# A change to a kernel

A Trainium2 kernel in Tile. Each change is traced through the code before it is run; then its result is given, and at the end why.

## The inputs

From the reference program:

~~~python
D_MODEL = 2048
BATCH = 1
SEQ = 512
DEPTH = 1
D_HGRN = D_MODEL // 2
HGRN_HEAD_DIM = 128
HGRN_HEADS = D_HGRN // HGRN_HEAD_DIM
D_CONV = D_MODEL - D_HGRN
D_MIX = D_HGRN + D_CONV
CONV_WIDTH = 3
CHUNK = 64
D_FF = -(-8 * D_MODEL // (3 * 256)) * 256
EPS = 1e-6
SPLIT_SIZES = (D_HGRN, D_HGRN, D_HGRN, D_HGRN, D_HGRN, D_CONV, D_CONV, D_CONV)
D_IN_PROJ = sum(SPLIT_SIZES)
SPLIT_OFFSETS = [int(o) for o in np.cumsum(SPLIT_SIZES)[:-1]]
kernel_name = "bidir_hgrn2_shortconv_hybrid"
_drawn_inputs = setup_inputs
def setup_inputs(seed: int = 0) -> dict:
    key = jax.random.key(seed)
    ks = jax.random.split(key, 12)
    f32 = jnp.float32
    nrm = lambda k, shape, fan_in: jax.random.normal(k, shape, f32) * (fan_in ** -0.5)
    return {
        "x": jax.random.normal(ks[0], (BATCH, SEQ, D_MODEL), f32),
        "attn_norm_w": 1.0 + 0.02 * jax.random.normal(ks[1], (DEPTH, D_MODEL), f32),
        "w_in": nrm(ks[2], (DEPTH, D_MODEL, D_IN_PROJ), D_MODEL),
        "lb_fwd": 0.1 * jax.random.normal(ks[3], (DEPTH, D_HGRN), f32),
        "lb_bwd": 0.1 * jax.random.normal(ks[4], (DEPTH, D_HGRN), f32),
        "hgrn_norm_w": 1.0 + 0.02 * jax.random.normal(ks[5], (DEPTH, D_HGRN), f32),
        "conv_w": nrm(ks[6], (DEPTH, CONV_WIDTH, D_CONV), CONV_WIDTH),
        "w_out": nrm(ks[7], (DEPTH, D_MIX, D_MODEL), D_MIX),
        "ffn_norm_w": 1.0 + 0.02 * jax.random.normal(ks[8], (DEPTH, D_MODEL), f32),
        "w_gate_up": nrm(ks[9], (DEPTH, D_MODEL, 2 * D_FF), D_MODEL),
        "w_down": nrm(ks[10], (DEPTH, D_FF, D_MODEL), D_FF),
        "final_norm_w": 1.0 + 0.02 * jax.random.normal(ks[11], (D_MODEL,), f32),
    }
def setup_inputs(seed=0):
    import zlib
    import numpy as np
    out = dict(_drawn_inputs(seed))
    spreads = {}
    factors = {'hgrn_norm_w': 7.588, 'ffn_norm_w': 4.744, 'final_norm_w': 2.903}
    for name, (base, spread) in spreads.items():
        noise = np.random.default_rng([zlib.crc32(name.encode()), seed]).standard_normal(out[name].shape)
        drawn = base * np.exp(spread * noise) if base else spread * noise
        out[name] = __import__('jax').numpy.asarray(drawn.astype(out[name].dtype))
    for name, factor in factors.items():
        out[name] = (out[name] * factor).astype(out[name].dtype)
    return out
~~~

## The kernel

This version passes the check below.

~~~python
import math
from contextlib import ExitStack
import concourse.bass as bass
import concourse.tile as tile
from concourse import mybir
F32 = mybir.dt.float32
F32R = mybir.dt.float32r
I32 = mybir.dt.int32
AF = mybir.ActivationFunctionType
ALU = mybir.AluOpType
PSUM = bass.MemoryType.PSUM
DRAM = bass.MemoryType.DRAM
P = 128
T = 512
DM = 2048
KT = DM // P
NH = 8
NCV = 8
WORK, WORK2 = 2, 1
CG = 3
DFF = 5632
FT = DFF // P
EPS = 1e-6
H = T // 2
QW = 8 * P
NJ = [8, 8, 6]
PDELAY, PRATE = 4, 4
PLAIN = [(), (1, 2, 4), (), ()]
RAWB, HLB = 4, 5
SPN, TPN, HPN = 39, 9, 19
C_ATT, C_LBF, C_LBB, C_HN, C_CV, C_FFN, C_FIN = 0, 16, 24, 32, 40, 64, 80
NSM = 96
def vap(t, off, dims):
    a = t[:]
    return bass.AP(a.tensor, a.offset + off, [list(a.ap[0])] + [list(d) for d in dims])
class K:
    def __init__(self, ctx, tc):
        self.tc, self.nc, self.ctx = tc, tc.nc, ctx
        self.n = 0
        self.const = self.pool(ctx, "const", 1)
        self.wp = self.pool(ctx, "wp", 3)
        self.dp = self.pool(ctx, "dp", 1, DRAM)
    def pool(self, ctx, name, bufs, space=None, **kw):
        if space is not None:
            kw["space"] = space
        return ctx.enter_context(self.tc.tile_pool(name=name, bufs=bufs, **kw))
    def nm(self, s):
        self.n += 1
        return f"{s}_{self.n}"
    def slot(self, dt=F32, pool=None):
        return (pool or self.tp).tile([P, T], dt, tag="s", name=self.nm("s"))
    def bank(self, tag):
        return self.ps.tile([P, T], F32, tag=tag, name=self.nm(tag), bufs=self.banks[tag])
    def constants(self, small):
        nc = self.nc
        c = self.const
        self.mhalf = c.tile([P, 4], F32, name="mhalf")
        nc.vector.memset(self.mhalf, -0.5)
        warm = c.tile([P, 4], F32, name="warm")
        nc.scalar.activation(warm, self.mhalf, AF.Sigmoid)
        self.sm = c.tile([P, NSM], F32, name="sm")
        nc.scalar.dma_start(out=self.sm, in_=small)
        self.ones = c.tile([P, P], F32, name="ones")
        nc.gpsimd.memset(self.ones, 1.0)
        self.ident = c.tile([P, P], F32, name="ident")
        self.block_diag(self.ident, 1)
    def block_diag(self, e, B):
        nc = self.nc
        n = P // B
        nc.gpsimd.affine_select(e, self.ones, [[-B, n], [0, B]], ALU.is_ge, 0.0, 0, 1)
        nc.gpsimd.affine_select(e, e, [[B, n], [0, B]], ALU.is_ge, 0.0, B - 1, -1)
    def rec_constants(self):
        nc, pool = self.nc, self.const
        self.masks = self.dp.tile([7, P, P], I32, name="masks")
        prev = self.ident
        for lb in range(7):
            if lb < 6:
                e = self.slot()[:, :P]
                self.block_diag(e, 2 << lb)
            else:
                e = self.ones
            m = self.slot(I32)[:, :P]
            nc.vector.tensor_tensor(out=m, in0=e, in1=prev, op=ALU.subtract)
            nc.sync.dma_start(out=self.masks[lb], in_=m)
            prev = e
        tmp = self.slot()
        d, base, ex, rs = [tmp[:, i * 16:(i + 1) * 16] for i in range(4)]
        lb = self.sm[:, C_LBF:C_LBF + 16]
        nc.vector.tensor_tensor(out=d, in0=lb, in1=lb, op=ALU.subtract)
        nc.vector.memset(base, math.e)
        nc.gpsimd.tensor_tensor(out=ex, in0=base, in1=d, op=ALU.pow)
        nc.vector.reciprocal(out=rs, in_=ex)
        nc.vector.tensor_tensor(out=ex, in0=ex, in1=rs, op=ALU.mult)
        self.lb = pool.tile([P, 16], F32, name="lb")
        nc.vector.tensor_tensor(out=self.lb, in0=ex, in1=ex, op=ALU.subtract)
        self.omlb = pool.tile([P, 16], F32, name="omlb")
        nc.vector.tensor_scalar(out=self.omlb, in0=self.lb, scalar1=-1.0, scalar2=1.0,
                                op0=ALU.mult, op1=ALU.add)
    def sub(self, out, a, b):
        self.nc.vector.tensor_tensor(out=out, in0=a, in1=b, op=ALU.subtract)
    def add(self, out, a, b):
        self.nc.vector.tensor_tensor(out=out, in0=a, in1=b, op=ALU.add)
    def mul(self, out, a, b):
        self.nc.vector.tensor_tensor(out=out, in0=a, in1=b, op=ALU.mult)
    def split(self, hi, lo, src):
        self.nc.scalar.copy(hi, src)
        self.sub(lo, src, hi.bitcast(F32))
    def split_scaled(self, hi, lo, src, w):
        self.nc.scalar.activation(hi, src, AF.Copy, scale=w)
        self.nc.vector.scalar_tensor_tensor(out=lo, in0=src, scalar=w, in1=hi.bitcast(F32),
                                            op0=ALU.mult, op1=ALU.subtract)
    def hl(self, src, w=None, pool=None):
        pool = pool or self.sp
        hi, lo = self.slot(F32R, pool), self.slot(F32R, pool)
        if w is None:
            self.split(hi, lo, src)
        else:
            self.split_scaled(hi, lo, src, w)
        return hi, lo
    def load(self, dram, n=DM, pieces=1):
        raw = self.wp.tile([P, DM], F32, tag="raw", name=self.nm("raw"), bufs=RAWB)
        c = n // pieces
        for i in range(pieces):
            s = slice(i * c, (i + 1) * c)
            self.nc.sync.dma_start(out=raw[:, s], in_=dram[:, s])
        return raw
    def wsplit(self, src, n=QW, pieces=1):
        hi = self.wp.tile([P, QW], F32R, tag="hi", name=self.nm("hi"), bufs=HLB)
        lo = self.wp.tile([P, QW], F32R, tag="lo", name=self.nm("lo"), bufs=HLB)
        c = n // pieces
        for i in range(pieces):
            s = slice(i * c, (i + 1) * c)
            self.split(hi[:, s], lo[:, s], src[:, s])
        return hi, lo
    def weights(self, dram, n=DM, pieces=1):
        raw = self.load(dram, n, pieces)
        p = max(1, pieces * QW // n)
        return [self.wsplit(raw[:, c:min(c + QW, n)], min(QW, n - c), p) for c in range(0, n, QW)]
    def mm3(self, out, ahi, alo, bhi, blo, start, stop, **kw):
        mm = self.nc.tensor.matmul
        mm(out, ahi, bhi, start=start, stop=False, **kw)
        mm(out, ahi, blo, start=False, stop=False, **kw)
        mm(out, alo, bhi, start=False, stop=stop, **kw)
    def gemm(self, ws, act, tick=None):
        ps = self.bank("g")
        n = len(act)
        for i, (k, (ah, al)) in enumerate(act):
            hi, lo = ws[k // 8]
            s = slice((k % 8) * P, (k % 8 + 1) * P)
            self.mm3(ps, hi[:, s], lo[:, s], ah, al, i == 0, i == n - 1)
            if tick:
                tick()
        return ps
    def rstd_steps(self, sq, n, tn=T, plus=None, keep=None, over=None, fill=lambda n: None):
        nc = self.nc
        g = tn // P
        ps = self.bank("m")
        for i in range(g):
            nc.tensor.matmul(ps[:, i:i + 1], sq[:, i * P:(i + 1) * P], self.ones[:, 0:1],
                             start=True, stop=True)
        ms = self.const.tile([P, 4], F32, tag="rs_ms", name=self.nm("ms"), bufs=2)
        fill(3)
        if keep is not None:
            nc.vector.tensor_copy(out=keep, in_=ps[:, :g])
        if plus is not None:
            self.add(ms, ps[:, :g], plus)
        nc.vector.tensor_scalar(out=ms[:, :g], in0=ps[:, :g] if plus is None else ms, scalar1=1.0 / n, scalar2=EPS,
                                op0=ALU.mult, op1=ALU.add)
        rc = self.const.tile([P, 4], F32, tag="rs_rc", name=self.nm("rc"), bufs=2)
        nc.gpsimd.tensor_tensor(out=rc[:, :g], in0=ms[:, :g], in1=self.mhalf[:, :g], op=ALU.pow)
        if over is not None:
            nc.vector.reciprocal(out=ms[:, :g], in_=over[:, :g])
            self.mul(rc[:, :g], rc[:, :g], ms[:, :g])
        fill(2)
        diag = self.slot()
        nc.vector.tensor_tensor(
            out=vap(diag, 0, [[P, g], [1, P]]), in0=vap(self.ident, 0, [[0, g], [1, P]]),
            in1=vap(rc, 0, [[1, g], [0, P]]), op=ALU.mult)
        yield
        pb = self.bank("m")
        nc.tensor.matmul(pb[:, :tn], self.ones, diag[:, :tn], start=True, stop=True)
        yield rc, pb
    def stationary(self, Kt, B):
        kc = self.slot()
        self.nc.scalar.copy(vap(kc, 0, [[2 * B, T // (2 * B)], [B, 2], [1, B]]),
                            vap(Kt, 0, [[2 * B, T // (2 * B)], [T + B, 2], [1, B]]))
        return kc
    def recurrence(self, q, Kt, T1, V, res):
        nc = self.nc
        rp = self.rp
        Qt = rp.tile([P, 2, T], F32, tag="Q", name=self.nm("Q"))
        self.mul(Qt[:, 0, :], q, T1[:, 1, :])
        self.mul(Qt[:, 1, :], q, T1[:, 0, :])
        A = rp.tile([P, 4, T], F32, tag="A", name=self.nm("A"))
        kd = self.slot()
        self.add(kd, Kt[:, 0, :], Kt[:, 1, :])
        self.mul(kd, kd, q)
        kc = self.stationary(Kt, 1)
        yield
        yield
        dc = self.bank("m")
        for g in range(4):
            nc.tensor.matmul(dc[:, g:g + 1], kd[:, g * P:(g + 1) * P], self.ones[:, 0:1],
                             start=True, stop=True)
        Ad = vap(A, 0, [[T + P, 4], [1, P]])
        self.mul(Ad, vap(self.ident, 0, [[0, 4], [1, P]]), vap(dc, 0, [[1, 4], [0, P]]))
        Tl, n = T1, T
        for lb in range(9):
            B = 1 << lb
            if B < P:
                ps = self.bank("r")
                for g in range(4):
                    dims = [[2 * B, P // (2 * B)], [T + B, 2], [1, B]]
                    nc.tensor.matmul(ps[:, g * P:(g + 1) * P], kc[:, g * P:(g + 1) * P],
                                     vap(Qt, g * P, dims), start=True, stop=True)
            elif B == P:
                ps = self.bank("r")
                for g in range(4):
                    d = g % 2
                    t = g ^ 1
                    nc.tensor.matmul(ps[:, g * P:(g + 1) * P], Kt[:, d, g * P:(g + 1) * P],
                                     Qt[:, 1 - d, t * P:(t + 1) * P], start=True, stop=True)
            else:
                for d in range(2):
                    ps = self.bank("r")
                    tq = 256 * (1 - d)
                    for j in range(2):
                        s = 2 * d + j
                        nc.tensor.matmul(ps[:, j * 256:(j + 1) * 256],
                                         Kt[:, d, s * P:(s + 1) * P],
                                         Qt[:, 1 - d, tq:tq + 256], start=True, stop=True)
                    nc.scalar.copy(A[:, 2 * d:2 * d + 2, tq:tq + 256],
                                   vap(ps, 0, [[256, 2], [1, 256]]))
                break
            np_ = T // (2 * B)
            kap = vap(Kt, 0, [[T + B, 2], [2 * B, np_], [1, B]])
            self.mul(kap, kap, vap(Tl, 1, [[n - 1, 2], [2, np_], [0, B]]))
            if 2 * B < P:
                kc = self.stationary(Kt, 2 * B)
            qb = vap(Qt, 0, [[2 * B, np_], [1, B]])
            self.mul(qb, qb, vap(Tl, n + 1, [[2, np_], [0, B]]))
            qf = vap(Qt, T + B, [[2 * B, np_], [1, B]])
            self.mul(qf, qf, vap(Tl, 0, [[2, np_], [0, B]]))
            if B < P:
                Tn = rp.tile([P, 2, n // 2], F32, tag=f"T{n // 2}", name=self.nm("T"))
                self.mul(Tn, vap(Tl, 0, [[n, 2], [2, n // 2]]), vap(Tl, 1, [[n, 2], [2, n // 2]]))
                Tl, n = Tn, n // 2
                nc.vector.copy_predicated(Ad, vap(self.masks, lb * P, [[0, 4], [1, P]]),
                                          vap(ps, 0, [[P, 4], [1, P]]))
            else:
                nc.scalar.copy(vap(A, P, [[1280, 2], [384, 2], [1, P]]),
                               vap(ps, 0, [[256, 2], [128, 2], [1, P]]))
            yield
        yield
        po = self.bank("r")
        for s in range(4):
            nc.tensor.matmul(po, V(s), A[:, s, :], start=(s == 0), stop=(s == 3))
        res.append(po)
def body(tc, xT, small, wi, wp, wo, wg, wd, out):
    with ExitStack() as ctx:
        k = K(ctx, tc)
        k.constants(small)
        k.sp = k.pool(ctx, "sp", SPN)
        k.tp = k.pool(ctx, "tp", TPN)
        k.ps = k.pool(ctx, "ps", 1, PSUM)
        k.banks = {"g": 4, "r": 3, "m": 1}
        x1d = k.dp.tile([KT, P, T], F32, name="x1d")
        fd = k.dp.tile([4, 8, P, T], F32, name="fd")
        md = k.dp.tile([KT, P, T], F32, name="md")
        gd = k.dp.tile([NH, P, T], F32, name="gd")
        zd = k.dp.tile([3, P, T], F32, name="zd")
        vd = k.dp.tile([8, P, 256], F32, name="vd")
        hfd = k.dp.tile([3, 8, 7, P, T], F32, name="hfd")
        E = mybir.EngineType
        by_hand = {E.PE, E.DVE, E.Activation}
        k.R = k.slot(pool=k.sp)
        k.rk = k.const.tile([P, 4], F32, name="rk")
        k.rec_constants()
        k.xsum = k.const.tile([P, 4], F32, name="xsum")
        k.ssum = k.slot(pool=k.sp)
        with ExitStack() as hctx:
            k.hp = k.pool(hctx, "hp0", HPN)
            with tc.manual_schedule(engines=by_hand):
                hT, F, rest = start(k, xT, wi, wp, vd, zd)
                ws, zs = stream(k, hT, F, rest, xT, wp, gd, md, zd)
        with tc.manual_schedule(engines={E.PE}):
            mhl = heads(k, ctx, hT, ws, zs, wi, wp, gd, vd, md)
        forms, rho = out_proj(k, xT, mhl, wo, x1d, fd)
        with tc.manual_schedule(engines=by_hand):
            ffn(k, forms, fd, rho, wg, wd, hfd, x1d, out)
def start(k, xT, wi, wp, vd, zd):
    nc = k.nc
    col = lambda i: k.sm[:, i:i + 1]
    neg = k.const.tile([P, 8], F32, name="neg")
    nc.vector.tensor_scalar_mul(out=neg, in0=k.sm[:, C_ATT + 8:C_ATT + 16], scalar1=-1.0)
    hT, F = {}, {}
    order = [j + 4 * i for i in (0, 2, 1, 3) for j in range(4)]
    def forms(j, xa, xb):
        w = col(C_ATT + 8 + j)
        stt = nc.vector.scalar_tensor_tensor
        b11, b12, b21, b22 = xa[:, :H], xa[:, H:], xb[:, :H], xb[:, H:]
        nc.scalar.activation(xa, xa, AF.Copy, scale=col(C_ATT + j))
        yield
        k.sub(b11, b12, b11)
        stt(out=b22, in0=b22, scalar=neg[:, j:j + 1], in1=b11, op0=ALU.mult, op1=ALU.add)
        stt(out=b21, in0=b21, scalar=w, in1=b22, op0=ALU.mult, op1=ALU.add)
        yield
        todo = []
        for i, (name, src) in enumerate((("t1", b11), ("t2", b22), ("t4", b21))):
            f = k.slot(F32R, k.sp if 3 * j + i < 5 else k.hp)
            nc.scalar.copy(f[:, :H], src)
            F[name, j] = f[:, :H], f[:, H:]
            todo.append((f[:, H:], src, f[:, :H].bitcast(F32)))
        yield
        for t in todo:
            k.sub(*t)
    later = []
    def work(n):
        for _ in range(n):
            if later:
                if next(later[0], "end") == "end":
                    later.pop(0)
    raw = [[k.wp.tile([P, DM], F32, tag="raw", name=k.nm("raw"), bufs=RAWB) for _ in range(2)]
           for _ in range(2)]
    pss = [[k.bank(t) for t in "gggg"], [k.bank(t) for t in "rrrm"]]
    xs = {}
    for n, kt in enumerate(order):
        x = xs[kt] = k.slot(pool=k.hp if kt % 8 < 6 else None)
        nc.sync.dma_start(out=x, in_=xT[kt])
        if kt % 2 == 0:
            j = kt // 2
            s = slice((j % 4) * T, (j % 4 + 1) * T)
            d = slice((j % 2) * T, (j % 2 + 1) * T)
            for i in range(2):
                nc.sync.dma_start(out=raw[i][j // 4][:, s], in_=wi[i, j // 4, :, s])
        if kt % 4 == 0:
            w = [[k.wp.tile([P, QW], F32R, tag=t, name=k.nm(t), bufs=HLB) for t in ("hi", "lo")]
                 for _ in range(2)]
        hT[kt] = k.hl(x, col(C_ATT + kt))
        if kt % 2 == 0:
            for i in range(2):
                k.split(w[i][0][:, d], w[i][1][:, d], raw[i][j // 4][:, s])
        sq = k.slot() if n else k.ssum
        nc.scalar.activation(sq, x, AF.Square)
        if n > 1:
            k.add(k.ssum, k.ssum, before)
        before = sq
        work(WORK)
        e = slice((kt % 4) * 256, (kt % 4 + 1) * 256)
        for i in range(2):
            for t in range(4):
                s = slice(t * P, (t + 1) * P)
                k.mm3(pss[i][t][:, :256], hT[kt][0][:, s], hT[kt][1][:, s], w[i][0][:, e],
                      w[i][1][:, e], n == 0, n == KT - 1)
        if kt >= 8:
            later.append(forms(kt - 8, xs[kt - 8], xs[kt]))
    k.add(k.ssum, k.ssum, before)
    ws = k.weights(wp[0])
    held = []
    for i in range(2):
        for t in range(4):
            if t % 2 == 0:
                v = k.slot()
            h = v[:, (t % 2) * 256:(t % 2 + 1) * 256]
            if t % 2:
                nc.vector.tensor_copy(out=h, in_=pss[i][t][:, :256])
            else:
                nc.scalar.copy(h, pss[i][t][:, :256])
            held.append(h)
    act = [(kt, hT[kt]) for kt in range(KT)]
    rs = k.rstd_steps(k.ssum, DM, keep=k.xsum)
    def t3(j, x):
        h, l = [a[:, H:].bitcast(F32) for a in hT[j + 8]]
        nc.vector.scalar_tensor_tensor(out=x, in0=x, scalar=col(C_ATT + j), in1=h,
                                       op0=ALU.mult, op1=ALU.subtract)
        k.sub(x, l, x)
    def rows():
        rc, pb = next(rs)
        nc.scalar.copy(k.R, pb)
        nc.vector.tensor_copy(out=k.rk, in_=rc)
        for n, h in enumerate(held):
            nc.scalar.activation(h, h, AF.Copy, scale=k.rk[:, n % 4:n % 4 + 1])
            nc.sync.dma_start(out=vd[n], in_=h)
    def store(i):
        z = k.slot()
        k.mul(z, zs[i], k.R)
        nc.sync.dma_start(out=zd[i], in_=z)
    zs = []
    for i in range(3):
        ticks = [lambda: work(WORK2)] * KT
        if i == 0:
            ticks[10] = lambda: next(rs)
        if i == 1:
            ticks[2] = rows
            ticks[5] = lambda: store(0)
        if i < 2:
            ticks[3] = lambda: ws.extend(k.weights(wp[i + 1]))
        else:
            b12 = load_b12(k, xT)
            ticks[2] = lambda: store(1)
            for j in range(8):
                ticks[8 + j] = lambda j=j: t3(j, b12[j])
        zs.append(k.gemm([ws.pop(0) for _ in range(2)], act, tick=lambda: ticks.pop(0)()))
    for j in range(8):
        F["b11", j] = [a[:, :H] for a in hT[j]]
        F["b21", j] = [a[:, :H] for a in hT[j + 8]]
        F["b22", j] = [a[:, H:] for a in hT[j + 8]]
        F["t3", j] = [a[:, H:] for a in hT[j]]
    def rest():
        while later:
            work(1)
            yield
        store(2)
        yield
        for j in range(8):
            hi, lo = F["t3", j]
            nc.scalar.copy(hi, b12[j])
            k.sub(lo, b12[j], hi.bitcast(F32))
            yield
    return hT, F, rest()
def load_b12(k, xT):
    got = []
    for j in range(0, 8, 2):
        x = k.slot()
        k.nc.sync.dma_start(out=vap(x, 0, [[H, 2], [1, H]]),
                            in_=bass.AP(xT.tensor, xT.offset + j * P * T + H,
                                        [[T, P], [P * T, 2], [1, H]]))
        got += [x[:, :H], x[:, H:]]
    return got
def conv(k, j, u, y):
    w = [k.sm[:, C_CV + 3 * j + i:C_CV + 3 * j + i + 1] for i in range(3)]
    k.nc.vector.tensor_scalar_mul(out=y, in0=u, scalar1=w[1])
    for a, c, i in ((y[:, 1:], u[:, :T - 1], 0), (y[:, :T - 1], u[:, 1:], 2)):
        yield
        k.nc.vector.scalar_tensor_tensor(out=a, in0=c, scalar=w[i], in1=a, op0=ALU.mult, op1=ALU.add)
def stream(k, hT, F, rest, xT, wp, gd, md, zd):
    nc = k.nc
    L = HLB - 1
    later = []
    u, y = {}, {}
    first = []
    def gate(h, z):
        s = k.slot()
        nc.scalar.activation(s, z, AF.Sigmoid)
        yield
        k.mul(z, z, s)
        nc.sync.dma_start(out=gd[h], in_=z)
    def taps(j, h):
        k.mul(u[j], u[j], h)
        yield
        y[j] = h
        yield from conv(k, j, u.pop(j), h)
    def gated(j, b):
        m = y.pop(j)
        k.mul(m, m, b)
        nc.sync.dma_start(out=md[8 + j], in_=m)
        yield
        nc.scalar.activation(b, m, AF.Square)
        yield
        if first:
            k.add(k.ssum, k.ssum, b)
        else:
            nc.vector.tensor_copy(out=k.ssum, in_=b)
            first.append(j)
    make = []
    def unit(rows, done):
        make.append((lambda n=len(make): Proj(k, [wp[r] for r in rows], F, n > 1),
                     lambda unit, p: unit.post(p, done)))
    for c in range(CG):
        js = 2 * c, 2 * c + 1
        unit([33 + 3 * j for j in js], lambda i, z, js=js: u.update({js[i]: z}))
        unit([34 + 3 * j for j in js], lambda i, z, js=js: later.append(taps(js[i], z)))
        unit([32 + 3 * j for j in js], lambda i, z, js=js: later.append(gated(js[i], z)))
        for g in [(0,), (1,), (2, 3)][c]:
            unit([24 + 2 * g + i for i in range(2)],
                 lambda i, z, g=g: later.append(gate(2 * g + i, z)))
    s = Stream(k, make, [], len(make))
    ws = []
    def restore():
        for j in range(8):
            k.split_scaled(hT[j][0][:, H:], hT[j][1][:, H:], b12[j],
                           k.sm[:, C_ATT + j:C_ATT + j + 1])
    for i in s.run(L, restore):
        for _ in range(2):
            next(rest, None)
        if later:
            if next(later[0], "end") == "end":
                later.pop(0)
        if i == len(s.steps) - 8:
            b12 = load_b12(k, xT)
            zs = []
            for n in range(3):
                zs.append(k.slot(pool=None if n else k.sp))
                nc.sync.dma_start(out=zs[n], in_=zd[n])
        if i in (len(s.steps) - 4, len(s.steps) - 2):
            if not ws:
                raw = k.load(wp[3])
            c = len(ws) * QW
            ws.append(k.wsplit(raw[:, c:c + QW]))
    while later:
        if next(later[0], "end") == "end":
            later.pop(0)
    return ws, zs
def heads(k, ctx, hT, w0, z0, wi, wp, gd, vd, md):
    nc = k.nc
    rctx = ExitStack()
    k.rp = k.pool(rctx, "rp", 1, reuse_waits="tile")
    masks = k.rp.tile([P, 7, P], I32, name="masks")
    col = lambda i: k.sm[:, i:i + 1]
    R, rk, ssum = k.R, k.rk, k.ssum
    act = [(kt, hT[kt]) for kt in [*range(8, KT), *range(8)]]
    pending = []
    count = []
    def tick():
        if pending and next(pending[0], "end") == "end":
            pending.pop(0)
    def segment():
        done, n = count
        count[0] += 1
        for _ in range(14 * (done + 1) // n - 14 * done // n):
            tick()
    def values_mm(w):
        two = [k.bank("g") for _ in range(2)]
        outs = [two[t // 2][:, (t % 2) * 256:(t % 2 + 1) * 256] for t in range(4)]
        for i, (kt, t) in enumerate((kt, t) for t in range(4) for kt in range(KT)):
            hi, lo = w[kt // 4]
            e = slice((kt % 4) * 256, (kt % 4 + 1) * 256)
            s = slice(t * P, (t + 1) * P)
            k.mm3(outs[t], hT[kt][0][:, s], hT[kt][1][:, s], hi[:, e], lo[:, e],
                  kt == 0, kt == KT - 1)
            if i % 2:
                segment()
        return outs
    def values(srcs):
        vs = []
        for t, src in enumerate(srcs):
            v = k.rp.tile([P, 256], F32, tag="v", name=k.nm("v"), bufs=8)
            nc.scalar.activation(v, src, AF.Copy, scale=rk[:, t:t + 1])
            vs.append(v)
        return vs
    def proj_mm(i):
        return k.gemm(w0 if i == 3 else k.weights(wp[i]), act, tick=segment)
    def evac(ps, pool=None):
        z = k.slot(pool=pool)
        k.mul(z, ps, R)
        return z
    def proj(i, pool=None):
        if i < 3:
            return z0[i]
        return evac(proj_mm(i), pool)
    mixed = {}
    mhl = []
    order = [*range(7), *range(8, 8 + 2 * CG), 7, *range(8 + 2 * CG, KT)]
    def again():
        i = order[len(mhl)]
        if i in mixed:
            m = mixed[i]
        else:
            m = k.slot()
            nc.sync.dma_start(out=m, in_=md[i])
        mhl.append((i, k.hl(m, pool=k.hp if len(mhl) < 9 else None)))
    def keep(i, m):
        sq = k.slot()
        nc.scalar.activation(sq, m, AF.Square)
        k.add(ssum, ssum, sq)
        if i in order[-2:]:
            mixed[i] = m
        else:
            nc.sync.dma_start(out=md[i], in_=m)
    def head_rest(h, q, Kt, T1):
        res = []
        yield from k.recurrence(
            q, Kt, T1, lambda s: V[h // 2][s][:, h % 2 * P:(h % 2 + 1) * P], res)
        g = k.slot()
        nc.sync.dma_start(out=g, in_=gd[h])
        o = k.slot()
        nc.scalar.copy(o, res[0])
        sq = k.slot()
        nc.scalar.activation(sq, o, AF.Square)
        yield
        for r in k.rstd_steps(sq, P):
            if r is None:
                yield
        k.mul(o, o, r[1])
        nc.vector.scalar_tensor_tensor(out=o, in0=o, scalar=col(C_HN + h), in1=g,
                                       op0=ALU.mult, op1=ALU.mult)
        keep(h, o)
    V = {}
    def v(i):
        if i < 2:
            V[i] = []
            for t in range(4):
                V[i].append(k.rp.tile([P, 256], F32, tag="v", name=k.nm("v"), bufs=8))
                nc.sync.dma_start(out=V[i][t], in_=vd[4 * i + t])
        else:
            V[i] = values(values_mm([x for j in range(2) for x in k.weights(wi[i, j])]))
    Q, C = {}, {}
    def q(h):
        z = Q[h] = proj(3 * h, k.sp)
        s = k.slot()
        nc.scalar.activation(s, z, AF.Sigmoid)
        k.mul(z, z, s)
    def fb(h):
        z0 = proj(3 * h + 1)
        z1 = proj(3 * h + 2)
        while pending:
            tick()
        Kt = k.rp.tile([P, 2, T], F32, tag="K", name=k.nm("K"))
        T1 = k.rp.tile([P, 2, T], F32, tag="T512", name=k.nm("T1"))
        for d, z in enumerate((z0, z1)):
            c = d * 8 + h
            nc.scalar.activation(T1[:, d, :], z, AF.Sigmoid)
            nc.scalar.activation(Kt[:, d, :], z, AF.Sigmoid, scale=-1.0)
            nc.vector.tensor_scalar(out=T1[:, d, :], in0=T1[:, d, :],
                                    scalar1=k.omlb[:, c:c + 1], scalar2=k.lb[:, c:c + 1],
                                    op0=ALU.mult, op1=ALU.add)
            nc.vector.tensor_scalar_mul(out=Kt[:, d, :], in0=Kt[:, d, :],
                                        scalar1=k.omlb[:, c:c + 1])
        pending.append(head_rest(h, Q.pop(h), Kt, T1))
    def c(i):
        j = i // 3 + 2 * CG
        C[i % 3] = proj(32 + 6 * CG + i, k.sp if i == 0 else None)
        if i % 3 == 2:
            b, u, hc = C[0], C[1], C[2]
            k.mul(u, u, hc)
            y = k.slot(pool=k.sp if j == NCV - 1 else None)
            for _ in conv(k, j, u, y):
                pass
            k.mul(y, y, b)
            keep(8 + j, y)
    size = {q: 16, v: 32, fb: 32, c: 16}
    windows = [[(q, 0), (fb, 0)],
               [(q, 1), (v, 0), (q, 2), (fb, 1)],
               [(q, 3), (v, 1), (q, 4), (fb, 2)],
               [(v, 2), (fb, 3)],
               [(q, 5), (q, 6), (fb, 4)],
               [(v, 3), (fb, 5)],
               [(q, 7), (fb, 6)],
               [(c, 0), (fb, 7)],
               [(c, 1), (c, 2), (c, 3)],
               [(c, 4), (c, 5)]]
    stored = [(q, 0), (fb, 0), (v, 0), (v, 1)]
    for n, window in enumerate(windows):
        count[:] = 0, sum(size[f] for f, i in window if (f, i) not in stored)
        for f, i in window:
            f(i)
        if n == 0:
            nc.sync.dma_start(out=masks, in_=bass.AP(k.masks.tensor, k.masks.offset,
                                                     [[P, P], [P * P, 7], [1, P]]))
            k.masks = masks
        if n == 8:
            while pending:
                tick()
            rctx.close()
            k.hp = k.pool(ctx, "hp", HPN, reuse_waits="tile")
    while len(mhl) < KT:
        again()
    return mhl
def out_proj(k, xT, mhl, wo, x1d, fd):
    nc = k.nc
    F = {}
    spilled = ["t1", "t2", "b22", "t3"]
    def form(name, j, src):
        p = [p for p in FORMS if FORMS[p] == name][0]
        if p in PLAIN[0]:
            nc.sync.dma_start(out=fd[spilled.index(name), j, :, :H], in_=src)
            return
        f = k.slot(F32R, k.sp)
        k.split(f[:, :H], f[:, H:], src)
        if name in spilled:
            nc.sync.dma_start(out=fd[spilled.index(name), j], in_=f.bitcast(F32))
        else:
            F[name, j] = (f[:, :H], f[:, H:])
    steps = k.rstd_steps(k.ssum, DM, plus=k.xsum)
    next(steps)
    X = {}
    total = None
    for i in range(KT):
        j = i // 2
        e = j + 8 * (i % 2)
        ws = k.weights(wo[e])
        xs = k.slot()
        nc.sync.dma_start(out=xs, in_=xT[e])
        ps = k.gemm(ws, mhl)
        x1 = k.slot()
        k.add(x1, ps, xs)
        nc.sync.dma_start(out=x1d[e], in_=x1)
        if i == 0:
            total = k.slot()
            nc.scalar.activation(total, x1, AF.Square)
            rc, pb = next(steps)
            S = k.slot(pool=k.sp)
            nc.scalar.copy(S, pb)
        else:
            nc.scalar.activation(xs, x1, AF.Square)
            k.add(total, total, xs)
        x = k.slot()
        nc.vector.scalar_tensor_tensor(out=x, in0=x1, scalar=k.sm[:, C_FFN + e:C_FFN + e + 1],
                                       in1=S, op0=ALU.mult, op1=ALU.mult)
        X[i % 2] = x
        if i % 2:
            b11, b12 = X[0][:, :H], X[0][:, H:]
            b21, b22 = X[1][:, :H], X[1][:, H:]
            form("b11", j, b11)
            form("b21", j, b21)
            form("b22", j, b22)
            k.sub(b11, b12, b11)
            form("t1", j, b11)
            k.sub(b12, b22, b12)
            form("t3", j, b12)
            k.sub(b22, b11, b22)
            form("t2", j, b22)
            k.add(b21, b21, b22)
            form("t4", j, b21)
    return F, k.rstd_steps(total, DM, over=rc)
ORDER = (1, 2, 4, 5, 6, 3, 7)
FORMS = {1: "b11", 2: "b21", 4: "t4", 5: "t1", 6: "t2", 3: "b22", 7: "t3"}
class Unit:
    def __init__(self, k, rows, F, dma=False, nj=8):
        self.k, self.rows, self.F, self.dma, self.nj = k, rows, F, dma, nj
    def load(self, row):
        n = self.nj * P
        r = self.k.load(self.rows[row], 2 * n)
        if row == 0:
            self.a11, self.a12 = r[:, :n], r[:, n:2 * n]
        else:
            self.a21, self.a22 = r[:, :n], r[:, n:2 * n]
            if self.dma:
                self.sum(self.a21, self.a22)
    def sum(self, out, a):
        if self.dma:
            self.k.nc.gpsimd.dma_start(out=out, in_=a, accum_op=ALU.add)
        else:
            self.k.add(out, out, a)
    def sums(self, p):
        k = self.k
        if p == 4 and not self.dma:
            self.sum(self.a21, self.a22)
        if p == 5:
            k.sub(self.a11, self.a11, self.a21)
        if p == (5 if self.dma else 6):
            self.sum(self.a12, self.a11)
        if p == (5 if self.dma else 3):
            self.sum(self.a22, self.a11)
    def wsplit(self, p):
        k, n = self.k, self.nj * P
        self.sums(p)
        src = getattr(self, {1: "a11", 2: "a12", 4: "a22", 5: "a21", 6: "a11", 3: "a12", 7: "a22"}[p])
        hi = k.wp.tile([P, QW], F32R, tag="hi", name=k.nm("hi"), bufs=HLB)[:, :n]
        k.nc.scalar.copy(hi, src)
        yield
        lo = k.wp.tile([P, QW], F32R, tag="lo", name=k.nm("lo"), bufs=HLB)[:, :n]
        k.sub(lo, src, hi.bitcast(F32))
        yield hi, lo
    def product(self, p, w):
        k = self.k
        bank = {1: "b", 2: "a", 3: "d", 4: "e", 5: "d", 6: "b", 7: "b"}[p]
        start = p in (1, 2, 4, 5)
        stop = p in (2, 3, 4, 7)
        if start:
            setattr(self, bank, k.bank("g" if bank in "bd" else "r"))
        ps = getattr(self, bank)
        for j in range(self.nj):
            s = slice(j * P, (j + 1) * P)
            bh, bl = self.F[FORMS[p], j]
            k.mm3(ps[:, :H], w[0][:, s], w[1][:, s], bh, bl, start and j == 0,
                  stop and j == self.nj - 1, skip_group_check=True)
    def post(self, p):
        k = self.k
        copy = k.nc.scalar.copy
        if p == 1:
            self.g, self.v = k.slot(), k.slot()
        g, v = self.g, self.v
        if p == 1:
            copy(g[:, :H], self.b[:, :H])
        elif p == 2:
            k.add(g[:, :H], g[:, :H], self.a[:, :H])
        elif p == 5:
            copy(v[:, :H], self.d[:, :H])
        elif p == 6:
            copy(g[:, H:], self.b[:, :H])
        elif p == 3:
            k.add(g[:, H:], g[:, H:], self.d[:, :H])
            self.s = k.slot()
        elif p == 7:
            copy(v[:, H:], self.b[:, :H])
    def lower(self):
        k, s, v = self.k, self.s, self.v
        k.add(s[:, H:], v[:, H:], v[:, :H])
        k.add(s[:, :H], v[:, H:], self.e[:, :H])
        return s
class Proj(Unit):
    def post(self, p, done):
        super().post(p)
        k = self.k
        if p == 3:
            k.mul(self.g, self.g, k.R)
            done(0, self.g)
        elif p == 7:
            s = self.lower()
            k.mul(s, s, k.R)
            done(1, s)
class GateUp(Unit):
    def post(self, p, rho, done):
        super().post(p)
        k, g = self.k, self.g
        if p == 3:
            k.mul(g, g, rho)
            k.nc.scalar.activation(self.s, g, AF.Sigmoid)
        elif p == 7:
            k.mul(g, g, rho)
            k.mul(g, g, self.s)
            k.mul(g, g, self.lower())
            done(g)
class Down(Unit):
    def post(self, p, add0, add1):
        super().post(p)
        if p == 7:
            for out, t in ((add0, self.g), (add1, self.lower())):
                self.k.nc.gpsimd.dma_start(out=out, in_=t, accum_op=ALU.add)
class Last(Unit):
    def post(self, p, x, y, done):
        k = self.k
        copy = k.nc.scalar.copy
        if p == 1:
            self.v = k.slot()[:, :H]
            copy(y[0][:, :H], self.b[:, :H])
        elif p == 2:
            k.add(y[0][:, :H], y[0][:, :H], self.a[:, :H])
        elif p == 4:
            k.add(y[1][:, :H], x[1][:, :H], self.e[:, :H])
        elif p == 5:
            copy(self.v, self.d[:, :H])
        elif p == 6:
            copy(y[0][:, H:], self.b[:, :H])
            k.add(self.v, self.v, x[1][:, H:])
        elif p == 3:
            k.add(y[0][:, H:], y[0][:, H:], self.d[:, :H])
            k.add(y[0], y[0], x[0])
            done(y[0], slice(0, T))
        elif p == 7:
            k.add(y[1][:, H:], self.v, self.b[:, :H])
            k.add(y[1][:, :H], y[1][:, :H], self.b[:, :H])
            done(y[1], slice(0, T))
class Final(Last):
    order = (1, 2, 4, 6, 7, 5, 3)
    def sums(self, p):
        k = self.k
        if p == 4:
            k.sub(self.a11, self.a11, self.a21)
        elif p == 6:
            self.sum(self.a12, self.a11)
            k.add(self.a22, self.a22, self.a11)
    def post(self, p, x, y, done):
        k = self.k
        copy = k.nc.scalar.copy
        lo, hi = slice(0, H), slice(H, T)
        if p == 1:
            copy(y[0][:, lo], self.b[:, :H])
            k.add(x[0][:, lo], x[0][:, lo], y[0][:, lo])
        elif p == 2:
            k.add(y[0][:, lo], x[0][:, lo], self.a[:, :H])
            done(y[0], lo)
        elif p == 4:
            k.add(x[1][:, lo], x[1][:, lo], self.e[:, :H])
        elif p == 6:
            k.add(x[0][:, hi], x[0][:, hi], self.b[:, :H])
        elif p == 7:
            k.add(y[1][:, lo], x[1][:, lo], self.b[:, :H])
            done(y[1], lo)
            k.add(x[1][:, hi], x[1][:, hi], self.b[:, :H])
        elif p == 5:
            k.add(y[1][:, hi], x[1][:, hi], self.d[:, :H])
            done(y[1], hi)
        elif p == 3:
            k.add(y[0][:, hi], x[0][:, hi], self.d[:, :H])
            done(y[0], hi)
class Stream:
    def __init__(self, k, make, zipped, last, begin=None):
        self.k, self.make, self.last, self.begin = k, make, last, begin
        self.units, self.splits, self.ws = {}, {}, {}
        steps = self.steps = []
        rest = []
        n = 0
        while n < len(make):
            group = [n, n + 1] if n in zipped else [n]
            s = [(m, p) for p in (ORDER if n < last else Final.order) for m in group]
            if len(group) == 1:
                steps += s[:2] + rest + s[2:5]
                rest = s[5:]
            else:
                steps += rest + s
                rest = []
            n += len(group)
        steps += rest
        for n in range(2):
            for row in range(2):
                self.load(n, row)
    def load(self, n, row):
        if row == 0:
            self.units[n] = self.make[n][0]()
        self.units[n].load(row)
    def wsplit(self, i):
        if 0 < i <= len(self.steps):
            n, p = self.steps[i - 1]
            self.ws[i - 1] = next(self.splits.pop(i - 1))
            if p in (3, 7) and n < len(self.make) - 2:
                self.load(n + 2, p // 7)
        if i < len(self.steps):
            n, p = self.steps[i]
            if self.begin:
                self.begin(n, p)
            self.splits[i] = self.units[n].wsplit(p)
            next(self.splits[i])
    def post(self, i):
        n, p = self.steps[i]
        self.make[n][1](self.units[n], p)
    def run(self, L, end=lambda: None):
        for i in range(L):
            self.wsplit(i)
        for i, (n, p) in enumerate(self.steps):
            self.wsplit(i + L)
            if i:
                self.post(i - 1)
            yield i
            self.units[n].product(p, self.ws.pop(i))
        end()
        self.post(i)
def ffn(k, F, fd, rsteps, wg, wd, hfd, x1d, out):
    nc = k.nc
    L = HLB - 1
    order = [16 * b + j + nj * i for b, nj in enumerate(NJ) for j in range(nj) for i in range(2)]
    later = []
    first = []
    rho = []
    def form(b, j, name, src, op=None, *ab):
        if op:
            op(src, *ab)
        i = list(FORMS.values()).index(name)
        if list(FORMS)[i] in PLAIN[1 + b]:
            nc.sync.dma_start(out=hfd[b, j, i, :, :H], in_=src)
            return
        f = k.slot(F32R)
        nc.scalar.copy(f[:, :H], src)
        yield
        k.sub(f[:, H:], src, f[:, :H].bitcast(F32))
        nc.sync.dma_start(out=hfd[b, j, i], in_=f.bitcast(F32))
    def forms(b, j, h0, h1):
        b11, b12, b21, b22 = h0[:, :H], h0[:, H:], h1[:, :H], h1[:, H:]
        before = None
        for args in (("b11", b11), ("b21", b21), ("b22", b22), ("t1", b11, k.sub, b12, b11),
                     ("t3", b12, k.sub, b22, b12), ("t2", b22, k.sub, b11, b22),
                     ("t4", b21, k.add, b21, b22)):
            now = form(b, j, *args)
            next(now, None)
            if before:
                next(before, None)
            before = now
            yield
        next(before, None)
    def done(n):
        def put(g):
            if n % 2 == 0:
                first.append(g)
            else:
                later.append(forms(n // 16, (n % 16) // 2, first.pop(), g))
        return put
    x, y = {}, {}
    sums = []
    def square(t, c):
        sq = k.slot()[:, c]
        nc.scalar.activation(sq, t[:, c], AF.Square)
        yield
        if sums:
            k.add(sums[0][:, c], sums[0][:, c], sq)
        else:
            sums.append(sq)
    def finish(c, end):
        rs = k.rstd_steps(sums[0][:, c], DM, H, fill=fill)
        next(rs)
        yield
        _, pb = next(rs)
        if not end:
            R = k.slot()[:, :H]
            nc.scalar.copy(R, pb[:, :H])
        yield
        for d in range(8):
            o = k.slot(pool=k.sp)
            for i in range(2):
                e = d + 8 * i
                nc.vector.scalar_tensor_tensor(
                    out=o[:, i * H:(i + 1) * H], in0=y[d][i][:, c],
                    scalar=k.sm[:, C_FIN + e:C_FIN + e + 1],
                    in1=pb[:, :H] if end else R, op0=ALU.mult, op1=ALU.mult)
                if i:
                    (nc.scalar if d % 2 else nc.sync).dma_start(
                        out=bass.AP(out.tensor, out.offset + d * P * T + c.start,
                                    [[T, P], [8 * P * T, 2], [1, H]]),
                        in_=vap(o, 0, [[H, 2], [1, H]]))
                yield
    def fill(n):
        for _ in range(n):
            if fin:
                next(fin[0], None)
    fin = []
    F = [F, {}, {}, {}]
    make = []
    for n in range(FT):
        f = order[n]
        make.append((lambda f=f, n=n: GateUp(k, (wg[f], wg[FT + f]), F[0], n > 3),
                     lambda u, p, n=n: u.post(p, rho[0] if rho else None, done(n))))
    for b in range(2):
        c = slice(b * DM, (b + 1) * DM)
        for d in range(8):
            make.append((lambda b=b, c=c, d=d: Down(k, (wd[d, :, c], wd[d + 8, :, c]), F[1 + b]),
                         lambda u, p, d=d: u.post(p, x1d[d], x1d[d + 8])))
    c = slice(2 * DM, DFF)
    for d in range(8):
        kind = Last if d < 6 else Final
        make.append((lambda d=d, kind=kind: kind(k, (wd[d, :, c], wd[d + 8, :, c]), F[3], d > 1, NJ[2]),
                     lambda u, p, d=d: u.post(p, x[d], y[d], lambda t, c: later.append(square(t, c)))))
    ends = [FT - 1, FT + 7, FT + 15]
    zipped = [0] + [n for e in ends for n in (e - 1, e + 1)] + [len(make) - 2]
    def begin(n, p):
        d = n - ends[2] - 1
        if d >= 0 and p == 1:
            y[d] = [k.slot(pool=k.hp if d < 3 else k.sp if d < 7 or e == d else None)
                    for e in (d, d + 8)]
            x[d] = [k.slot() for e in (d, d + 8)]
            for i in range(2):
                nc.sync.dma_start(out=x[d][i], in_=x1d[d + 8 * i])
    s = Stream(k, make, zipped, len(make) - 2, begin)
    steps = s.steps
    def work():
        if later:
            if next(later[0], "end") == "end":
                later.pop(0)
    wait = []
    plain = []
    halves = []
    def reload(phase, p, step):
        nj = 8 if phase == 0 else NJ[phase - 1]
        for j in range(nj):
            f = k.slot(F32R, pool=k.hp if p in (5, 6) or p == 3 and nj == 8 and j < HPN - 16 else k.sp)
            i = list(FORMS).index(p)
            src = fd[i - 3, j] if phase == 0 else hfd[phase - 1, j, i]
            if p in PLAIN[phase]:
                nc.sync.dma_start(out=f[:, H:].bitcast(F32), in_=src[:, :H])
                plain.append((step + PDELAY, f))
            else:
                nc.sync.dma_start(out=f.bitcast(F32), in_=src)
            F[phase][FORMS[p], j] = (f[:, :H], f[:, H:])
    def splits_due(i):
        while halves:
            f = halves.pop(0)
            k.sub(f[:, H:], f[:, H:].bitcast(F32), f[:, :H].bitcast(F32))
        while plain and plain[0][0] <= i and len(halves) < PRATE:
            f = plain.pop(0)[1]
            nc.scalar.copy(f[:, :H], f[:, H:].bitcast(F32))
            halves.append(f)
    quiet = steps.index((ends[0] + 1, 1))
    for p in ORDER[3:]:
        reload(0, p, -PDELAY)
    for i in s.run(L):
        n, p = steps[i]
        if i:
            while wait and wait[0][0] < i:
                reload(*wait.pop(0)[1:], i - 1)
        if not 0 <= i - quiet < 6:
            work()
        splits_due(i)
        if i == len(steps) - 3:
            while later:
                work()
            f = finish(slice(0, H), False)
            next(f)
            fin.append(f)
        elif i > len(steps) - 3:
            fill(1 if i < len(steps) - 1 else 4)
        if i == 2:
            next(rsteps)
        if i == 5:
            _, pb = next(rsteps)
            rho.append(k.slot(pool=k.sp))
            nc.scalar.copy(rho[0], pb)
        if n in ends:
            wait.append((i + (2 if p in (5, 6, 3) else 0), ends.index(n) + 1, p))
    while later:
        work()
    end = finish(slice(H, T), True)
    next(end)
    fill(3)
    next(end)
    fill(KT)
    for _ in end:
        pass
    assert not wait
def layout(x, attn_norm_w, w_in, lb_fwd, lb_bwd, hgrn_norm_w, conv_w, w_out, ffn_norm_w,
           w_gate_up, w_down, final_norm_w):
    import numpy as np
    c = np.ascontiguousarray
    cols = lambda v: np.asarray(v).reshape(-1, P).T
    x, w_in, w_out = np.asarray(x), np.asarray(w_in)[0], np.asarray(w_out)[0]
    wgu, wdn = np.asarray(w_gate_up)[0], np.asarray(w_down)[0]
    conv = np.asarray(conv_w)[0].reshape(3, 8, P).transpose(2, 1, 0).reshape(P, 24)
    small = np.concatenate([cols(attn_norm_w), cols(lb_fwd), cols(lb_bwd), cols(hgrn_norm_w), conv,
                            cols(ffn_norm_w), cols(final_norm_w)], axis=1)
    win = w_in.reshape(KT, P, 64, P)
    order = [t for h in range(NH) for t in (h, 8 + h, 16 + h)] + [*range(32, 40)]
    order += [t for j in range(NCV) for t in (40 + j, 48 + j, 56 + j)]
    wp = win[:, :, order, :].transpose(2, 1, 0, 3).reshape(56, P, DM)
    wi = w_in[:, 3072:4096].reshape(2, 8, P, 4, 256).transpose(3, 0, 2, 1, 4).reshape(4, 2, P, DM)
    return {
        "xT": c(x[0].T).reshape(KT, P, T),
        "small": c(small),
        "wi": c(wi),
        "wp": c(wp),
        "wo": c(w_out.reshape(KT, P, KT, P).transpose(2, 1, 0, 3).reshape(KT, P, DM)),
        "wg": c(wgu.reshape(KT, P, 2 * FT, P).transpose(2, 1, 0, 3).reshape(2 * FT, P, DM)),
        "wd": c(wdn.reshape(FT, P, KT, P).transpose(2, 1, 0, 3).reshape(KT, P, DFF)),
    }
def kernel(**inputs):
    import numpy as np
    import concourse.bacc as _bacc
    from concourse.bass_utils import run_bass_kernel_spmd as _run
    arrays = layout(**inputs)
    nc = _bacc.Bacc("TRN2", target_bir_lowering=False, num_devices=1)
    args = [nc.dram_tensor(n, a.shape, mybir.dt.from_np(a.dtype), kind="ExternalInput").ap()
            for n, a in arrays.items()]
    args.append(nc.dram_tensor("outT", (KT, P, T), F32, kind="ExternalOutput").ap())
    with tile.TileContext(nc) as tc:
        body(tc, *args)
    r = _run(nc, [arrays], core_ids=[0])
    got = r.results[0]["outT"]
    return np.ascontiguousarray(got.reshape(DM, T).T).reshape(1, T, DM)
~~~

## The check

Each version is built for the chip and then run in the instruction-level simulator with its race detector on. The run must end, and the outputs must be finite and agree with the reference within bounds. A version can fail by a data race, a semaphore race, a deadlock, NaN or inf, wrong values, a read of memory that it has not written, or a refusal by the build. The simulator fills memory that was never written with NaN and refuses most reads of bytes that still belong to an earlier tile. Tile gives a tile its slot at its first write; tiles of one tag take their slots in the order in which the code first writes them, while other ready work may be reordered; a deadlock over slots is found when the kernel is built.

## Change 1, to the kernel above

~~~diff
--- before.py
+++ after.py
@@ -283,8 +283,11 @@
             with tc.manual_schedule(engines=by_hand):
                 hT, F, rest = start(k, xT, wi, wp, vd, zd)
                 ws, zs = stream(k, hT, F, rest, xT, wp, gd, md, zd)
+        h = heads(k, ctx, hT, ws, zs, wi, wp, gd, vd, md)
+        with tc.manual_schedule(engines=by_hand):
+            next(h)
         with tc.manual_schedule(engines={E.PE}):
-            mhl = heads(k, ctx, hT, ws, zs, wi, wp, gd, vd, md)
+            mhl, = h
         forms, rho = out_proj(k, xT, mhl, wo, x1d, fd)
         with tc.manual_schedule(engines=by_hand):
             ffn(k, forms, fd, rho, wg, wd, hfd, x1d, out)
@@ -648,6 +651,7 @@
             nc.sync.dma_start(out=masks, in_=bass.AP(k.masks.tensor, k.masks.offset,
                                                      [[P, P], [P * P, 7], [1, P]]))
             k.masks = masks
+            yield
         if n == 8:
             while pending:
                 tick()
@@ -655,7 +659,7 @@
             k.hp = k.pool(ctx, "hp", HPN, reuse_waits="tile")
     while len(mhl) < KT:
         again()
-    return mhl
+    yield mhl
 def out_proj(k, xT, mhl, wo, x1d, fd):
     nc = k.nc
     F = {}
~~~

### Trace

1. Hunks in diff order.
   - `body`: `heads(...)` is now called outside any schedule block. `next(h)` runs under `by_hand` (PE, DVE, Activation) and `mhl, = h` runs under `{E.PE}`.
   - `heads`, `n == 0`: a bare `yield` follows `k.masks = masks`.
   - `heads`, end: `return mhl` becomes `yield mhl`.
   - No shape, index, tag, bank or buffer count changes.

2. Does the Python protocol hold? `heads` now contains `yield`, so calling it runs nothing, and `k.rp` is not yet opened. `next(h)` runs the set-up and window 0, then stops at the bare yield with value None. `mhl, = h` resumes, runs `if n == 8` (false for n=0), windows 1 to 9 and `again()`, and receives the list. Unpacking asks for one more item; nothing follows `yield mhl`, so the generator ends. Exactly one value arrives, and `mhl` is the list of 16 pairs that `out_proj` takes. The nested helpers `q`, `fb`, `c` and `v` contain no new yield; `head_rest` already was a generator.

3. Are names in `body` harmed? `h` is new there; the module constant is `H`. `hctx`, `hT`, `ws` and `zs` are untouched and bound before the call. Arguments bind at the call, but the body reads `k.R`, `k.rk`, `k.ssum` at `next(h)`, after `start` and `stream` set and filled them.

4. What lies in the first part? `windows[0] = [(q, 0), (fb, 0)]`, both in `stored`, so `count` is `[0, 0]`. `segment` divides by `n`, but it is only called from `proj_mm` and `values_mm`. `proj(0)`, `proj(1)`, `proj(2)` all return `z0[i]`, so no gemm runs and no division by zero occurs. No PE instruction is traced in this part; PE order is unchanged.

5. Could the fixed ACT and DVE order form a cycle? The written order is: ACT sigmoid into `s`; DVE `k.mul(z, z, s)`; then for d=0: ACT sigmoid into `T1[:, 0]`, ACT sigmoid into `Kt[:, 0]`, DVE on T1, DVE on Kt; the same for d=1. DVE waits only on ACT instructions written earlier, and ACT's inputs are `zs[0..2]`, loaded by sync DMA from `zd`. Those loads were traced in `stream` at `len(s.steps) - 8`, after `store(0..2)`. No ACT instruction here waits on a later DVE one.

6. Can the `tp` slot for `s` be unavailable? TPN is 9. Live from `stream` are `zs[1]`, `zs[2]` (`zs[0]` is in `sp`) and the four `b12` tiles, which `restore` reads last, inside `s.run`. The `g` and `s` tiles of the last units end in `later`, drained by `while later` before `stream` returns. Every release precedes window 0 in program order on ACT, DVE, PE or a store DMA. At worst `s` waits for those, and none depends on window 0. Later `tp` tiles of windows 1 onwards are written after `s` in code, so they cannot take its slot first. This closes.

7. `rp` follows `hp0` in SBUF. `k.rp = k.pool(rctx, "rp", 1, reuse_waits="tile")` now executes under `by_hand`, still after `hctx` exits. T1 and Kt may land on form tiles that PE reads in the last products. Could ACT, stuck on that wait, starve PE? The last products need `hi`, `lo` splits, and `wsplit(i + L)` issues them at least four steps earlier, before window 0 on both queues. The final `restore` and `s.post(i)` also precede. ACT therefore waits on PE work whose inputs are already issued, so no cycle exists.

8. Does the pool outlive its schedule block? `rctx` opens in the first block and closes at `n == 8` in the second. `k.hp` opens in the `{E.PE}` block and closes with `ctx`, so a pool's lifetime is not tied to the block.

9. Masks. The DMA reads DRAM `k.masks`, written in `rec_constants`, into the `rp` tile; `k.masks = masks` precedes the yield. `copy_predicated` reads `k.masks` only inside `recurrence`, and `head_rest` is merely appended to `pending` in window 0; the first `tick` comes in window 1. Written before read, under the same name.

10. Do `K` and `T512` cross the boundary safely? Head 0's generator holds `Q.pop(0)`, `Kt`, `T1` as arguments; head 1's `fb` runs `while pending: tick()` before creating new ones, so with one slot per tag the old readers precede the new writers in code. Values and arithmetic are identical.

11. Weighing: nothing found. The riskiest new access is the by-hand ACT sigmoid into T1 over former `hp0` bytes while PE finishes the stream. It closes because `s.run` issues every split before its product and window 0 has no matmul or gemm of its own. The forecast is that the version passes, with a small remainder for a slot-order surprise at the block boundary.

Verdict before the run: it passes the check (chance of passing: 88 in 100).

### Result

The version deadlocked.

~~~text
DeadlockException: Deadlock detected!
Tile s_470_3913 (needed by I-3914, InstActivation from kernel.py::447) is waiting for a slot of tag 's' of pool 'tp' (bufs=9); all of that tag's slots are held by s_434_3608, s_435_3609, s_455_3833, s_457_3837, s_458_3839, s_459_3841, s_460_3843, s_462_3847, s_463_3849.
Tile raw_536_4445 (needed by I-4446, InstDMACopy from kernel.py::125) is waiting for a slot of tag 'raw' of pool 'wp' (bufs=4); all of that tag's slots are held by raw_429_3569, raw_476_3978, raw_503_4235, raw_523_4351.
If the tiles on a line above must be live at the same time, raise bufs= for their tag or give some of them another tag.
  line 1135, in kernel: with tile.TileContext(nc) as tc:
~~~

## Trying a fix

Line 447 is the sigmoid in `gate`; `s_470` belongs to head 4's gate at `i == len(s.steps) - 6`. The nine holders are `g` and `v` of unit 11 (434, 435), `g` of unit 12 (455), four `b12` tiles (457 to 460), and `zs[1]`, `zs[2]` (462, 463). Only `fb(0)` reads the last two. Before the change, its ACT sigmoids were free to run ahead and release them; `next(h)` under `by_hand` fixes them behind this gate, so ACT waits for itself. Step 6 counted only the end of `stream`. One step later `lower()` writes unit 11's `s`: eleven tiles for TPN 9. The `raw_536` line is likely a consequence. A repair must keep both `zs` tiles out of these steps; loading them after `s.run`, whose `restore` has the last `b12` reads, keeps TPN and the fixed order.

~~~diff
--- before.py
+++ after.py
@@ -492,8 +492,4 @@
         if i == len(s.steps) - 8:
             b12 = load_b12(k, xT)
-            zs = []
-            for n in range(3):
-                zs.append(k.slot(pool=None if n else k.sp))
-                nc.sync.dma_start(out=zs[n], in_=zd[n])
         if i in (len(s.steps) - 4, len(s.steps) - 2):
             if not ws:
@@ -501,4 +497,8 @@
             c = len(ws) * QW
             ws.append(k.wsplit(raw[:, c:c + QW]))
+    zs = []
+    for n in range(3):
+        zs.append(k.slot(pool=None if n else k.sp))
+        nc.sync.dma_start(out=zs[n], in_=zd[n])
     while later:
         if next(later[0], "end") == "end":
~~~

Without the two `zs` tiles the tail peaks at nine: four `b12`, `g` and `v` of unit 11, `g` of unit 12, the gate's `s` and unit 11's `s`. That fits TPN 9 exactly. After `restore`, four unit and gate tiles plus two `zs` make six. `zs[0]` still finds an `sp` slot once a form is finished. The tight peak and a hidden wait over `rp` bytes in window 0 remain as risks; neither shows a cycle in the code. Chance of passing: 85 in 100.

The patched version passed the check.

The pass confirms that the build no longer stalls once `zs` loads after `s.run`; both hunks form one move, so nothing in it is untested. The slot totals rest on the recount, and the patched version was not run on a chip. The patch cures the fault and keeps window 0 `by_hand`. It writes the three `zs` loads after the last eight steps instead of among them. The try said that a repair must keep both `zs` tiles out of these steps; that was too strict, since `TPN = 11` would cover the counted peak, if SBUF has room. That alternative was not run.

## Why change 1 failed

The deciding rules are the stated first-write order within a tag and the fixed order of a by-hand engine. Together they mean that a first write on a by-hand engine cannot count on a slot whose release needs an instruction of that engine that is fixed behind it. A release by an earlier instruction, or by another engine or a DMA that does not wait for this one, still counts. Before the change `heads` ran under `engines={E.PE}`, which left ACT free there, and that freedom alone protected a tail that asks for more than `TPN` slots in written order.

On a chip. The build stops while the instructions are being ordered, so no program exists and nothing reaches a chip.

The trace in hindsight. Step 6 failed. It listed `zs[1]`, `zs[2]` and four `b12` tiles, then claimed "Every release precedes window 0". Yet `proj` returns `z0[i]`, and `fb(0)` reads `zs[1]` and `zs[2]` in window 0 itself. It also tested the wrong tile: the `s` of `q(0)`, not the earlier `s` of `gate`.

"drained by `while later` before `stream` returns" took Python order for a guarantee that slots were available before that drain.

Step 5 checked only whether window 0 waits on later work, never whether earlier `stream` work waits on window 0. Step 11's "nothing found" falls with this. Step 7 looked at waits over `rp` bytes, where this cycle does not lie. Its "at least four steps earlier" holds for `hi` only: `wsplit` writes each `lo` one call later, three steps before its product. That is still before window 0.

To carry over. When a block's instructions become fixed in written order on an engine, list the tiles whose last reader is in that block behind a first write of the same tag (here that of `q(0)`), and count the slots of their tag at every earlier first write of that tag, on whatever engine or DMA, since those reads can no longer run early to free a slot.
